# A change to a kernel

A Trainium2 kernel in Tile. Each change is traced through the code before it is run; then its result is given, and at the end why.

## The inputs

From the reference program:

~~~python
D_MODEL = 1024
BATCH = 1
SEQ = 1024
DEPTH = 2
MIX_WIDTH = D_MODEL
CONV_CH = MIX_WIDTH // 2
CONV_WIDTH = 31
SG_CH = MIX_WIDTH - CONV_CH
SG_HEADS = 4
SG_HEAD_DIM = SG_CH // SG_HEADS
SG_CHUNK = 128
IN_AB = 2 * CONV_CH + 2 * SG_CH
DIFF_HEAD_DIM = 64
DIFF_HEADS = D_MODEL // (2 * DIFF_HEAD_DIM)
Q_BLOCK = 128
N_BUCKETS = 32
MAX_DISTANCE = 128
D_FF = 4 * D_MODEL
N_EVEN = (DEPTH + 1) // 2
N_ODD = DEPTH // 2
RMS_EPS = 1e-6
LN_EPS = 1e-5
SUBLN_EPS = 1e-5
kernel_name = "hybrid_conv_gmlp_diffattn_adaln_encoder"
_drawn_inputs = setup_inputs
def setup_inputs(seed: int = 0) -> dict:
    key = jax.random.key(seed)
    ks = iter(jax.random.split(key, 40))
    nrm = lambda shape, s: jax.random.normal(next(ks), shape, jnp.float32) * s
    gain = lambda shape: 1.0 + nrm(shape, 0.02)
    D = D_MODEL
    return {
        "x": nrm((BATCH, SEQ, D), 1.0),
        "c": nrm((BATCH, D), 1.0),
        "mix_norm_g": gain((DEPTH, D)),
        "mix_mod_w": nrm((DEPTH, D, 3 * D), 0.5 * D ** -0.5),
        "mix_mod_b": nrm((DEPTH, 3 * D), 0.02),
        "ab_w_in": nrm((N_EVEN, D, IN_AB), D ** -0.5),
        "conv_w": nrm((N_EVEN, CONV_WIDTH, CONV_CH), CONV_WIDTH ** -0.5),
        "conv_b": nrm((N_EVEN, CONV_CH), 0.02),
        "conv_ln_g": gain((N_EVEN, CONV_CH)),
        "conv_ln_b": nrm((N_EVEN, CONV_CH), 0.02),
        "sg_ln_g": gain((N_EVEN, SG_CH)),
        "sg_ln_b": nrm((N_EVEN, SG_CH), 0.02),
        "sg_w": nrm((N_EVEN, SG_HEADS, SG_CHUNK, SG_CHUNK), SG_CHUNK ** -0.5),
        "sg_b": nrm((N_EVEN, SG_HEADS, SG_CHUNK), 0.02),
        "ab_w_out": nrm((N_EVEN, MIX_WIDTH, D), MIX_WIDTH ** -0.5),
        "attn_w_qkv": nrm((N_ODD, D, 3 * D), D ** -0.5),
        "lam_q1": nrm((N_ODD, DIFF_HEAD_DIM), 0.1),
        "lam_k1": nrm((N_ODD, DIFF_HEAD_DIM), 0.1),
        "lam_q2": nrm((N_ODD, DIFF_HEAD_DIM), 0.1),
        "lam_k2": nrm((N_ODD, DIFF_HEAD_DIM), 0.1),
        "subln_g": gain((N_ODD, 2 * DIFF_HEAD_DIM)),
        "attn_w_out": nrm((N_ODD, D, D), D ** -0.5),
        "rel_bias_table": nrm((N_BUCKETS, DIFF_HEADS), 0.2),
        "mlp_norm_g": gain((DEPTH, D)),
        "mlp_mod_w": nrm((DEPTH, D, 3 * D), 0.5 * D ** -0.5),
        "mlp_mod_b": nrm((DEPTH, 3 * D), 0.02),
        "mlp_w1": nrm((DEPTH, D, D_FF), D ** -0.5),
        "mlp_w2": nrm((DEPTH, D_FF, D), D_FF ** -0.5),
        "final_norm_g": gain((D,)),
    }
def setup_inputs(seed=0):
    import zlib
    import numpy as np
    out = dict(_drawn_inputs(seed))
    spreads = {}
    factors = {'mix_norm_g': 8.0,
     'conv_b': 64.0,
     'conv_ln_g': 64.0,
     'conv_ln_b': 64.0,
     'sg_ln_g': 8.0,
     'sg_ln_b': 8.0,
     'sg_b': 8.0,
     'lam_q1': 3.654,
     'lam_q2': 5.672,
     'lam_k2': 4.53,
     'subln_g': 64.0,
     'rel_bias_table': 28.517,
     'mlp_norm_g': 4.735,
     'final_norm_g': 7.55}
    for name, (base, spread) in spreads.items():
        noise = np.random.default_rng([zlib.crc32(name.encode()), seed]).standard_normal(out[name].shape)
        drawn = base * np.exp(spread * noise) if base else spread * noise
        out[name] = __import__('jax').numpy.asarray(drawn.astype(out[name].dtype))
    for name, factor in factors.items():
        out[name] = (out[name] * factor).astype(out[name].dtype)
    return out
~~~

## The kernel

This version passes the check below. Parts that the changes do not touch are left out, as marked.

~~~python
import math
from contextlib import ExitStack
import numpy as np
import concourse.bass as bass
import concourse.tile as tile
from concourse import mybir
from concourse._compat import with_exitstack
F32 = mybir.dt.float32
F32R = mybir.dt.float32r
AF = mybir.ActivationFunctionType
ALU = mybir.AluOpType
SB = bass.MemoryType.SB
PSUM = bass.MemoryType.PSUM
DRAM = bass.MemoryType.DRAM
P = 128
D = 1024
T = 1024
KT = D // P
C = 512
NC = T // C
H = 8
FF = 4096
NPH = 4
LAM_INIT = 0.8 - 0.6 * math.exp(-0.3)
RMS_EPS = 1e-6
LN_EPS = 1e-5
SUB_EPS = 1e-5
TAPS = 31
PAD = TAPS // 2
DVE_TAPS = 21
V_MIXG, V_MLPG, V_FING = 0, 16, 32
V_MODB = 40
V_CW = V_MODB + 96
V_CB = V_CW + 124
V_CLG, V_CLB = V_CB + 4, V_CB + 8
V_SLG, V_SLB = V_CB + 12, V_CB + 16
V_SUB = V_CB + 20
NV = V_SUB + 1
@with_exitstack
def trunk(ctx: ExitStack, tc: tile.TileContext, t_in, out):
    nc = tc.nc
    dve, act, pool, pe, sp = nc.vector, nc.scalar, nc.gpsimd, nc.tensor, nc.sync
    def f32(ap):
        return ap.bitcast(F32)
    def opened(**kw):
        return tc.tile_pool(reuse_waits="tile", **kw)
    const = ctx.enter_context(tc.tile_pool(name="const", bufs=1))
    dram = ctx.enter_context(tc.tile_pool(name="dram", bufs=1, space=DRAM))
    wp = ctx.enter_context(tc.tile_pool(name="wp", bufs=3))
    hp = ctx.enter_context(tc.tile_pool(name="hp", bufs=1))
    tmp = ctx.enter_context(tc.tile_pool(name="tmp", bufs=1))
    small = ctx.enter_context(tc.tile_pool(name="small", bufs=6))
    NOSYNC = mybir.DependencyInfo(mybir.DependencyClass.NoSync, mybir.DependencyReason.DATA)
    vec = const.tile([P, NV], F32, name="vec")
    mod = const.tile([P, 96], F32, name="mod")
    gA = const.tile([P, 32], F32, name="gA")
    ident = const.tile([P, P], F32, name="ident")
    ones_r = const.tile([P, P], F32R, name="ones_r")
    one = tmp.tile([P, P], F32, name="one", tag="sq", bufs=2)
# ... lines 60 to 62 left out
    eps_r = const.tile([P, 1], F32, name="eps_r")
    eps_l = const.tile([P, 1], F32, name="eps_l")
    pool.memset(eps_r, RMS_EPS)
    pool.memset(eps_l, LN_EPS)
    def load(dst, src):
        sp.dma_start(out=dst, in_=src)
    psb = []
    def bank():
        return psb[-1].tile([P, C], F32, name="ps", tag="mm")
    later = []
    def soon(fn, tiles=2):
        later.append([tiles, fn])
    def tick(n=1):
        for e in later:
            e[0] -= n
        while later and later[0][0] < 0:
            later.pop(0)[1]()
    def prep(src, own=None):
        raw = wp.tile([P, D], F32, name="raw", tag="raw", bufs=3)
        load(raw, src)
        hi = (own or wp).tile([P, D], F32R, name="whi", tag="whi", bufs=1 if own else 3)
        lo = (own or wp).tile([P, D], F32R, name="wlo", tag="wlo", bufs=1 if own else 3)
        act.copy(out=hi, in_=raw)
        pool.tensor_tensor(out=lo, in0=raw, in1=f32(hi), op=ALU.subtract)
        return hi, lo
    class Stream:
        def __init__(self, srcs, ahead=2):
            self.srcs, self.ahead, self.got, self.n = srcs, ahead, {}, 0
        def get(self, i):
            while self.n < min(len(self.srcs), i + 1 + self.ahead):
                self.got[self.n] = prep(self.srcs[self.n])
                self.n += 1
            return self.got[i]
    newest = [None]
    def mm3(ps, wh, wl, ah, al, first, last, resumed=False):
        pe.matmul(ps, wh, ah, start=first, stop=False, skip_group_check=resumed)
        pe.matmul(ps, wh, al, start=False, stop=False, skip_group_check=resumed)
        newest[0] = pe.matmul(ps, wl, ah, start=False, stop=last, skip_group_check=resumed)
    def kcol(k):
        return slice(k * P, (k + 1) * P)
    condp = ExitStack()
    cond = condp.enter_context(tc.tile_pool(name="cond", bufs=1, side="right"))
    cact = cond.tile([P, D], F32, name="cact")
    load(cact, bass.AP(t_in["c"].tensor, t_in["c"].offset, [[0, P], [1, D]]))
    csig = wp.tile([P, D], F32, name="raw", tag="raw", bufs=3)
    act.activation(out=csig, in_=cact, func=AF.Sigmoid)
    dve.tensor_tensor(out=cact, in0=cact, in1=csig, op=ALU.mult)
    def mod_unit(d, n, on_dve, after=None):
        raw = cond.tile([P, D], F32, name="mraw", tag="mraw", bufs=2)
        load(raw, t_in["modw"][d, n])
        acc = mod[:, d * 24 + n:d * 24 + n + 1]
        if on_dve:
            i = dve.tensor_tensor_reduce(out=raw, in0=raw, in1=cact, op0=ALU.mult, op1=ALU.add,
                                         scale=1.0, scalar=0.0, accum_out=acc)
        else:
            i = pool.tensor_tensor(out=raw, in0=raw, in1=cact, op=ALU.mult)
            act.activation(out=raw, in_=raw, func=AF.Copy, accum_out=acc)
        if after is not None:
            tc.add_manual_dep(i.ins, after.ins.name, NOSYNC, reason="in the background")
    G_COL = [V_MIXG, V_MLPG, V_MIXG + 8, V_MLPG + 8]
    def mod_fin(d, n0, n1):
        cols = slice(d * 24 + n0, d * 24 + n1)
        vb = slice(V_MODB + d * 24 + n0, V_MODB + d * 24 + n1)
        dve.tensor_tensor(out=mod[:, cols], in0=mod[:, cols], in1=vec[:, vb], op=ALU.add)
        if 8 <= n0 < 16:
            a, b = n0 - 8, n1 - 8
            dve.scalar_tensor_tensor(out=gA[:, d * 8 + a:d * 8 + b], in0=mod[:, cols], scalar=1.0,
                                     in1=vec[:, G_COL[d] + a:G_COL[d] + b], op0=ALU.add, op1=ALU.mult)
    def shift(d, m):
        return mod[:, d * 24 + m:d * 24 + m + 1]
    def gate(d, m):
        return mod[:, d * 24 + 16 + m:d * 24 + 17 + m]
    def gcol(d, m):
        return gA[:, d * 8 + m:d * 8 + m + 1]
    def vcol(v):
        return vec[:, v:v + 1]
    background = []
    def bg(n=1):
        for _ in range(n):
            if background:
                background.pop(0)()
    def queue_mod(d, groups, after=None):
        for n0 in groups:
            for n in range(n0, n0 + 8):
                on_dve = d != 1 or n % 2 == 0
                background.append(lambda d=d, n=n, on_dve=on_dve: mod_unit(d, n, on_dve, after or newest[0]))
            background.append(lambda d=d, n0=n0: mod_fin(d, n0, n0 + 8))
    def pin(after):
        t = act.preload_act_table_set("natural_log_exp_and_others")
        tc.add_manual_dep(t.ins, after.ins.name, NOSYNC, reason="table load")
        return t
    def rstd_of(ps, n, eps_t, width=C, after=None):
        v = tmp.tile([P, C], F32, name="v", tag="ht", bufs=3)[:, :width]
        dve.tensor_scalar(out=v, in0=ps, scalar1=1.0 / n, scalar2=eps_t, op0=ALU.mult, op1=ALU.add)
        return newton(v, ps, 1.0 / n, eps_t, width, after)
    def newton(v, src, scale, bias, width=C, after=None):
        ln = tmp.tile([P, C], F32, name="ln", tag="ln")[:, :width]
# ... lines 160 to 163 left out
        r = tmp.tile([P, C], F32, name="r", tag="r", bufs=2)[:, :width]
# ... lines 165 to 170 left out
    class Norm:
        def __init__(self, on_pe=False):
            self.on_pe = on_pe
            self.s, self.n, self.rstd, self.last = {}, {}, {}, {}
        def add(self, c, xt, width=C):
            n = self.n[c] = self.n.get(c, 0) + 1
            sq = tmp.tile([P, C], F32, name="sq", tag="sq", bufs=2)[:, :width]
# ... lines 178 to 184 left out
            elif n == 2:
                ss = tmp.tile([P, C], F32, name="ss", tag="ss", bufs=2)[:, :width]
# ... lines 187 to 190 left out
        def fin(self, c, width=C, pinned=False):
            if not self.on_pe:
                ps = bank()[:, :width]
                self.last[c] = pe.matmul(ps, ones, self.s[c], start=True, stop=True)
                self.s[c] = ps
            self.rstd[c] = rstd_of(self.s[c], D, eps_r, width, self.last[c] if pinned else None)
        def h(self, c, m, xt, d):
            t = tmp.tile([P, C], F32, name="ht", tag="ht", bufs=3)
            dve.scalar_tensor_tensor(out=t, in0=xt, scalar=gcol(d, m), in1=self.rstd[c], op0=ALU.mult, op1=ALU.mult)
            if d % 2:
                hf = hp.tile([P, C], F32, name="hf", tag="h", bufs=32)
                act.activation(out=hf, in_=t, func=AF.Identity, bias=shift(d, m))
                return hf
            hh = hp.tile([P, C], F32R, name="hh", tag="h", bufs=32)
            hl = hp.tile([P, C], F32R, name="hl", tag="h", bufs=32)
            if m % 2 and d > 1:
                act.activation(out=t, in_=t, func=AF.Identity, bias=shift(d, m))
                act.copy(out=hh, in_=t)
# ... lines 209 to 213 left out
    def split(out_h, out_l, src, lo_eng=None):
        act.copy(out=out_h, in_=src)
        (lo_eng or dve).tensor_tensor(out=out_l, in0=src, in1=f32(out_h), op=ALU.subtract)
    def open_x():
        st = ExitStack()
        xp = st.enter_context(opened(name="xp", bufs=1, side="right"))
        return st, [[xp.tile([P, C], F32, name=f"x{m}_{c}") for c in range(NC)] for m in range(KT)]
# ... lines 221 to 225 left out
    def upd(ps, d, m, c, xin=None):
        xo = x[m][c]
        dve.scalar_tensor_tensor(out=xo, in0=ps, scalar=gate(d, m), in1=xo if xin is None else xin,
                                 op0=ALU.mult, op1=ALU.add)
    def gemm(ps, w, acts, ks, c, first=True, last=True):
        wh, wl = w
        for k in ks:
            mm3(ps, wh[:, kcol(k)], wl[:, kcol(k)], acts[k][c][0], acts[k][c][1],
                first and k == ks[0], last and k == ks[-1])
    ks8 = list(range(KT))
    def project(get_w, acts, order, d, dn, pinned=False, part=None):
# ... lines 237 to 259 left out
        for g in groups:
            w = [get_w(m) for m in g]
            for c in range(NC):
                if g[0] == 5 and c == 1:
                    for m in range(5):
                        nrm.add(1, x[m][1])
                for m, wm in zip(g, w):
                    tick()
                    ps = bank()
                    gemm(ps, wm, acts, order, c)
# ... lines 270 to 272 left out
                if g[0] == 5:
                    def ready(c=c):
                        nrm.fin(c, pinned=pinned and c == 0)
                        for m in range(KT):
                            hn[m][c] = nrm.h(c, m, x[m][c], dn)
                    soon(ready)
        return hn
    with opened(name="mix", bufs=1) as mp, opened(name="mixps", bufs=8, space=PSUM) as psum:
# ... lines 281 to 287 left out
        def stripes(name):
            return Stream([t_in[name][i] for i in range(4)], ahead=1)
# ... lines 290 to 303 left out
            def part(m, c, kk):
                ws = slice((kk % 2) * C + m * P, (kk % 2) * C + (m + 1) * P)
                mm3(gps[m][c], wh[:, ws], wl[:, ws], h[kk][c][0], h[kk][c][1], kk == 0, kk == KT - 1)
# ... lines 307 to 317 left out
        sgw = mp.tile([P, 512], F32, name="sgw")
        sgb = mp.tile([P, 4, P], F32, name="sgb")
# ... lines 320 to 323 left out
        tb = small.tile([32, H], F32, name="tb", tag="tb", bufs=1)
        load(tb, t_in["tbl"])
        oh = [mp.tile([32, T], F32, name="oh", tag="pr", bufs=2) for _ in range(2)]
# ... lines 327 to 329 left out
        def glu(i, c, pg, pv):
            if c == 0:
                a = mp.tile([P, T + 2 * PAD], F32, name="ap", tag="ap", bufs=4)
                pool.memset(a[:, 0:PAD], 0.0)
                pool.memset(a[:, PAD + T:], 0.0)
                padded.append(a)
            sg = tmp.tile([P, C], F32, name="sg", tag="ht", bufs=3)
            act.activation(out=sg, in_=pg, func=AF.Sigmoid)
            dve.tensor_tensor(out=padded[i][:, PAD + c * C:PAD + (c + 1) * C], in0=pv, in1=sg, op=ALU.mult)
# ... lines 339 to 341 left out
        tsp = dram.tile([H, 2048], F32, name="tsp")
        tsr = [dram.tile([P, 2048], F32, name=f"tsr{j}") for j in range(2)]
        for j in range(4):
# ... lines 345 to 347 left out
            trow = tmp.tile([H, C], F32, name="trow", tag="sq", bufs=2)
            act.activation(out=trow, in_=ps[0:H, :], func=AF.Copy, scale=-1.0)
            load(tsp[:, js], trow)
        lv = tmp.tile([P, 4, 64], F32, name="lv", tag="ss", bufs=2)
        load(lv.rearrange("p a b -> p (a b)"), bass.AP(t_in["lam"].tensor, t_in["lam"].offset, [[0, P], [1, 256]]))
        ls = small.tile([P, 2], F32, name="ls", tag="ls", bufs=1)
        nlam = const.tile([P, 1], F32, name="nlam")
# ... lines 355 to 359 left out
        subg = const.tile([P, 1], F32, name="subg")
# ... lines 361 to 382 left out
        mv = small.tile([P, 8, 2], F32, name="mv", tag="mv", bufs=1)
        vr = small.tile([P, 8], F32, name="vr", tag="vr", bufs=1)
        for t in range(8):
            g = mrp.tile([P, C], F32, name="vg", tag="vg", bufs=8)
            act.activation(out=g, in_=vps[t], func=AF.Gelu)
            st6 = small.tile([P, 6], F32, name="st6", tag="st6", bufs=2)
# ... lines 389 to 393 left out
        vv = small.tile([P, 8], F32, name="vv", tag="vv", bufs=1)
        vt = small.tile([P, 8], F32, name="vt", tag="vt", bufs=1)
# ... lines 396 to 409 left out
        def gating(g):
            for c in range(NC):
                pm = bank()
                for n in range(4):
                    pe.matmul(pm[:, n * P:(n + 1) * P], vg[c * 4 + n][:, g * P:(g + 1) * P],
                              sgw[:, g * P:(g + 1) * P], start=n == 0, stop=n == 3)
                tt = tmp.tile([P, C], F32, name="tt", tag="ht", bufs=3)
                dve.scalar_tensor_tensor(
                    out=tt.rearrange("p (n q) -> p n q", q=P), in0=pm.rearrange("p (n q) -> p n q", q=P),
                    scalar=vcol(V_SLG + g), in1=sgb[:, g:g + 1, :].broadcast_to([P, 4, P]),
                    op0=ALU.mult, op1=ALU.add)
                dve.tensor_tensor(out=zs[g][c], in0=zs[g][c], in1=tt, op=ALU.mult)
        for g in range(4):
            w = wu.get(g)
            us = []
            for c in range(NC):
                pu = bank()
                gemm(pu, w, h, ks8, c)
                u = mrp.tile([P, C], F32, name="u", tag="u", bufs=8)
# ... lines 429 to 436 left out
        def htile():
            return (hp.tile([P, C], F32R, name="zh", tag="h", bufs=32),
                    hp.tile([P, C], F32R, name="zl", tag="h", bufs=32))
# ... lines 440 to 449 left out
        def project_half(half, c, i):
            w = wu.get(4 + 4 * (1 - half) + i)
            for m in (2 * (i % 4), 2 * (i % 4) + 1):
                tick()
                ps = bank()
                for k in range(4):
                    ws = kcol((m % 2) * 4 + k)
                    mm3(ps, w[0][:, ws], w[1][:, ws], *z[4 * half + k][c], k == 0, k == 3)
                upd(ps, 0, m, c)
                if half == 0:
                    nrm.add(c, x[m][c])
# ... lines 461 to 463 left out
        for i in range(4):
            a = padded[i]
            a0 = mp.tile([P, T], F32, name="a0", tag="cv", bufs=6)
            a1 = mp.tile([P, T], F32, name="a1", tag="cv", bufs=6)
            def cw(w):
                return vcol(V_CW + w * 4 + i)
            act.activation(out=a1, in_=a[:, DVE_TAPS:DVE_TAPS + T], func=AF.Copy, scale=cw(DVE_TAPS))
            for w in range(DVE_TAPS + 1, TAPS):
                pr = mp.tile([P, T], F32, name="pr", tag="pr", bufs=2)
                act.activation(out=pr, in_=a[:, w:w + T], func=AF.Copy, scale=cw(w))
                conv_end = pool.tensor_tensor(out=a1, in0=a1, in1=pr, op=ALU.add)
            dve.tensor_scalar(out=a0, in0=a[:, 0:T], scalar1=cw(0), scalar2=vcol(V_CB + i), op0=ALU.mult, op1=ALU.add)
            for w in range(1, DVE_TAPS):
                dve.scalar_tensor_tensor(out=a0, in0=a[:, w:w + T], scalar=cw(w), in1=a0, op0=ALU.mult, op1=ALU.add)
            dve.tensor_tensor(out=a0, in0=a0, in1=a1, op=ALU.add)
            acc.append(a0)
        queue_mod(1, [8, 0], conv_end)
        queue_mod(1, [16])
        bg(18)
        rs = []
        for c in range(NC):
            cs = slice(c * C, (c + 1) * C)
            pmean = bank()
            for i in range(4):
                pe.matmul(pmean, ones, acc[i][:, cs], start=i == 0, stop=i == 3)
            pvar = bank()
            for i in range(4):
                y = acc[i][:, cs]
                dve.scalar_tensor_tensor(out=y, in0=pmean, scalar=-1.0 / 512, in1=y, op0=ALU.mult, op1=ALU.add)
                sq = tmp.tile([P, C], F32, name="sq", tag="sq", bufs=2)
                act.activation(out=sq, in_=y, func=AF.Square)
                last = pe.matmul(pvar, ones, sq, start=i == 0, stop=i == 3)
            rs.append(rstd_of(pvar, 512, eps_l, after=last if c == 0 else None))
        for c in range(NC):
            cs = slice(c * C, (c + 1) * C)
            for i in range(4):
                y = acc[i][:, cs]
                dve.tensor_tensor(out=y, in0=y, in1=rs[c], op=ALU.mult)
                sg = tmp.tile([P, C], F32, name="sg", tag="ht", bufs=3)
                act.activation(out=sg, in_=y, func=AF.Sigmoid, scale=vcol(V_CLG + i), bias=vcol(V_CLB + i))
                dve.tensor_scalar(out=y, in0=y, scalar1=vcol(V_CLG + i), scalar2=vcol(V_CLB + i),
                                  op0=ALU.mult, op1=ALU.add)
                dve.tensor_tensor(out=y, in0=y, in1=sg, op=ALU.mult)
                z[i][c] = htile()
                split(*z[i][c], y)
        for i in range(4):
            for c in range(NC):
                project_half(1, c, i)
        h = [[None] * NC for _ in range(KT)]
        for c, seq in ((0, (0, 1, 2, 3)), (1, (3, 2, 1, 4))):
            for i in seq:
                project_half(0, c, i)
            def ready(c=c):
                nrm.fin(c, pinned=c == 0)
                for m in range(KT):
                    h[m][c] = nrm.h(c, m, x[m][c], 1)
            soon(ready)
    UP = ("X1", "Z", "Y1", "X2", "Y2", "X3", "X4")
    DOWN = ("X1", "Y1", "X2", "Y2", "X3", "Z", "X4")
    LAST_USE = {"Y2": 0, "X3": 2, "X4": 3}
    def mlp(l, d, nxt):
        with opened(name="mlp", bufs=1) as mp, opened(name="mlpps", bufs=4, space=PSUM) as psum:
            psb.append(psum)
            nrm = Norm()
            f = [[hp.tile([P, C], F32, name="f", tag="h", bufs=32) for c in range(NC)] for m in range(KT)]
            tt = [mp.tile([P, C], F32, name=f"t{k}") for k in range(4)]
            raw = {}
            def fetch(g, q):
                if g == 2 * NPH:
                    return
                for u in range(2):
                    if q == 0 or (q, u) == (1, 0):
                        t = wp.tile([P, D], F32, name="raw", tag="raw", bufs=3)
                    else:
                        t = mp.tile([P, D], F32, name="raw", tag=f"raw{q}{u}")
                    load(t, t_in["wm"][l, g, q, u])
                    raw[g, q, u] = t
            def left(g, p, u):
                a11, a12, a21, a22 = (raw[g, q, u] for q in range(4))
                src = {"X1": a11, "Z": a12, "Y1": a21, "X2": a21, "Y2": a11, "X3": a21, "X4": a22}[p]
                eng = pool if g == 0 else dve
                if p == "Y1":
                    eng.tensor_tensor(out=a21, in0=a21, in1=a22, op=ALU.add)
                elif p == "X2":
                    eng.tensor_tensor(out=a21, in0=a21, in1=a11, op=ALU.subtract)
                elif p == "Y2":
                    eng.tensor_tensor(out=a11, in0=a12, in1=a21, op=ALU.subtract)
                elif p == "X3":
                    eng.tensor_tensor(out=a21, in0=a22, in1=a21, op=ALU.subtract)
                hi = wp.tile([P, D], F32R, name="whi", tag="whi", bufs=3)
                lo = wp.tile([P, D], F32R, name="wlo", tag="wlo", bufs=3)
                split(hi, lo, src, pool)
                return hi, lo
            def right(g, p, k, c1):
                b = h if g % 2 == 0 else f
                b11, b12, b21, b22 = b[k][c1], b[k][1 - c1], b[4 + k][c1], b[4 + k][1 - c1]
                t = tt[k] if g % 2 == 0 else b12
                hi = mp.tile([P, C], F32R, name="bhi", tag="b", bufs=12)
                lo = mp.tile([P, C], F32R, name="blo", tag="b", bufs=12)
                src = {"X1": b11, "Z": b21, "Y1": t, "X2": t, "Y2": b22, "X4": t}.get(p)
                if p == "Y1":
                    dve.tensor_tensor(out=t, in0=b12, in1=b11, op=ALU.subtract)
                elif p == "X2":
                    dve.tensor_tensor(out=t, in0=b22, in1=t, op=ALU.subtract)
                elif p == "X3":
                    src = tmp.tile([P, C], F32, name="t3", tag="ht", bufs=3)
                    dve.tensor_tensor(out=src, in0=t, in1=b11, op=ALU.subtract)
                elif p == "X4":
                    dve.tensor_tensor(out=t, in0=b21, in1=t, op=ALU.subtract)
                split(hi, lo, src)
                return hi, lo
            def relu2(t, src):
                dve.scalar_tensor_tensor(out=t, in0=src, scalar=0.0, in1=src, op0=ALU.max, op1=ALU.mult)
            def up_done(p, i, ps):
                (c11, c12), (c21, c22) = f[i], f[4 + i]
                if p in ("X1", "Y1", "X2"):
                    act.copy(out={"X1": c11, "Y1": c22, "X2": c12}[p], in_=ps)
                elif p == "X4":
                    act.activation(out=c21, in_=ps, func=AF.Relu)
                    act.activation(out=c21, in_=c21, func=AF.Square)
                else:
                    t = {"Z": c11, "Y2": c12, "X3": c22}[p]
                    dve.tensor_tensor(out=t, in0=ps, in1=t, op=ALU.add)
                    relu2(t, t)
            def down_done(p, i, ps, c1):
                m = i if p in ("X1", "Z", "X2", "Y2") else 4 + i
                c = c1 if p in ("X1", "Z", "X4") else 1 - c1
                dve.scalar_tensor_tensor(out=x[m][c], in0=ps, scalar=gate(d, m), in1=x[m][c],
                                         op0=ALU.mult, op1=ALU.add)
            steps = [(g, p) for g in range(2 * NPH) for p in (DOWN if g % 2 else UP)]
            def c1_of(g):
                return 1 if g == 2 * NPH - 1 else 0
            for q in range(4):
                fetch(0, q)
            lw = {(0, u): left(0, "X1", u) for u in range(2)}
            rw = {(0, k): right(0, "X1", k, 0) for k in range(4)}
            banks = {}
            for j, (g, p) in enumerate(steps):
                c1 = c1_of(g)
                if j == 1:
                    with tc.high_priority(offset=200):
                        tick(9)
                ahead = steps[j + 1] if j + 1 < len(steps) else None
                def prep_left(u):
                    if ahead:
                        lw[j + 1, u] = left(*ahead, u)
                        if u == 1:
                            gn, pn = ahead
                            if pn in LAST_USE:
                                fetch(gn + 1, LAST_USE[pn])
                            if pn == ("Z" if gn % 2 else "Y2"):
                                fetch(gn + 1, 1)
                def prep_right(k):
                    if ahead:
                        rw[j + 1, k] = right(*ahead, k, c1_of(ahead[0]))
                for u in range(2):
                    tick()
                    pair = (2 * u, 2 * u + 1)
                    if p in ("X1", "Y1", "Z"):
                        for i in pair:
                            banks[p[0], i] = psum.tile([P, C], F32, name="ps", tag="X" if p == "X1" else "mm")
                    for k in range(4):
                        for i in pair:
                            ws = slice((i % 2) * C + k * P, (i % 2) * C + (k + 1) * P)
                            wh, wl = lw[j, u]
                            mm3(banks[p[0], i], wh[:, ws], wl[:, ws], *rw[j, k],
                                k == 0 and p in ("X1", "Y1", "Z"), k == 3, p not in ("X1", "Y1", "Z"))
                        if k == 0:
                            prep_left(u)
                        elif k < 3:
                            prep_right(2 * u + k - 1)
                    for i in pair:
                        if g % 2 == 0:
                            up_done(p, i, banks[p[0], i])
                        else:
                            down_done(p, i, banks[p[0], i], c1)
                            if g == 2 * NPH - 1 and p in ("Y2", "X3", "Z", "X4"):
                                m = i if p in ("Y2", "Z") else 4 + i
                                c = 0 if p in ("Y2", "X3") else 1
                                nrm.add(c, x[m][c])
                if g == 2 * NPH - 1 and p in ("X3", "X4"):
                    soon(lambda c=0 if p == "X3" else 1: nxt(nrm, (c, None)))
                bg(2 if 1 < j < 7 else j > 6)
            if l == 1:
                tick(9)
    queue_mod(2, [8, 0, 16])
    queue_mod(3, [8, 0, 16])
    xsp = dram.tile([KT, NC, P, C], F32, name="xsp")
    def xs(m, sub):
        t = x[m][sub[0]]
        return t if sub[1] is None else t[:, sub[1] * 256:sub[1] * 256 + 256]
    def to_attn(nrm, sub):
        c = sub[0]
        nrm.fin(c)
        if c == 0:
            bg(100)
        for m in range(KT):
            h[m][c] = nrm.h(c, m, x[m][c], 2)
            load(xsp[m, c], x[m][c])
    to_attn.parts = ((0, None), (1, None))
    mlp(0, 1, to_attn)
    osp = dram.tile([H, 2, P, T], F32, name="osp")
    sed = dram.tile([H, NC, 4, P], F32, name="sed")
    ast = ctx.enter_context(ExitStack())
    ap = ast.enter_context(opened(name="at", bufs=1))
    atps = ctx.enter_context(ExitStack())
    psum = atps.enter_context(opened(name="atps", bufs=2, space=PSUM))
    psb.append(psum)
    if True:
        ws = Stream([t_in["wqkv"][m] for hd in range(H) for m in (8 + hd, hd, 16 + hd)], ahead=1)
        SC = -(64 ** -0.5)
        QUOTA = [(2, 5, 0, 0), (2, 5, 0, 0), (2, 3, 0, 0), (2, 4, 0, 0), (2, 3, 0, 0), (2, 4, 0, 0), (2, 3, 0, 0), (2, 4, 0, 0)]
        UNITS = (((0, 0), (1, 0), (2, 0), (0, 1), (1, 1), (2, 1)), ((0, 0), (0, 1), (1, 0), (2, 0), (1, 1), (2, 1)))
        def qkv(hd):
            K = [ap.tile([P, T], F32R, name=f"K{j}", tag="K", bufs=4) for j in range(2)]
            Vh = ap.tile([P, KT, P], F32R, name="Vh", tag="V", bufs=4)
            Vl = ap.tile([P, KT, P], F32R, name="Vl", tag="V", bufs=4)
            Q = [None] * NC
            res = (K, Q, Vh, Vl)
            yield res
            for which, c in UNITS[hd > 0]:
                cs = slice(c * C, (c + 1) * C)
                wh, wl = ws.get(3 * hd + which)
                tick()
                ps = bank()
                for k in range(KT):
                    mm3(ps, wh[:, kcol(k)], wl[:, kcol(k)], h[k][c][0], h[k][c][1], k == 0, k == KT - 1)
                    if k < KT - 1:
                        yield None
                with tc.high_priority(offset=300):
                    if which == 0:
                        act.copy(out=K[0][0:64, cs], in_=ps[0:64])
                        act.copy(out=K[1][64:128, cs], in_=ps[64:128])
                        dve.tensor_tensor(out=K[0][64:128, cs], in0=ps[0:64], in1=f32(K[0][0:64, cs]), op=ALU.subtract)
                        dve.tensor_tensor(out=K[1][0:64, cs], in0=ps[64:128], in1=f32(K[1][64:128, cs]), op=ALU.subtract)
                    elif which == 1:
                        qs = [ap.tile([P, C], F32R, name="Q", tag="Q", bufs=10) for _ in range(4)]
                        Q[c] = qs
                        act.activation(out=qs[0][0:64], in_=ps[0:64], func=AF.Copy, scale=SC)
                        act.activation(out=qs[2][64:128], in_=ps[64:128], func=AF.Copy, scale=SC)
                        dve.scalar_tensor_tensor(out=qs[1][0:64], in0=ps[0:64], scalar=SC, in1=f32(qs[0][0:64]),
                                                 op0=ALU.mult, op1=ALU.subtract)
                        dve.scalar_tensor_tensor(out=qs[3][64:128], in0=ps[64:128], scalar=SC, in1=f32(qs[2][64:128]),
                                                 op0=ALU.mult, op1=ALU.subtract)
                        for q in (0, 1):
                            load(f32(qs[q][64:128]), f32(qs[q][0:64]))
                            load(f32(qs[2 + q][0:64]), f32(qs[2 + q][64:128]))
                    else:
                        vT = tmp.tile([P, C], F32, name="vT", tag="ss", bufs=2)
                        act.copy(out=vT, in_=ps)
                        pt = bank()
                        for n in range(4):
                            pe.transpose(pt[:, n * P:(n + 1) * P], vT[:, n * P:(n + 1) * P], ident)
                        vs = slice(c * 4, c * 4 + 4)
                        split(Vh[:, vs, :].rearrange("p a b -> p (a b)"), Vl[:, vs, :].rearrange("p a b -> p (a b)"), pt)
                yield None
        class Head:
            def __init__(self, hd, K, Q, Vh, Vl):
                self.hd, self.K, self.Q, self.V = hd, K, Q, (Vh, Vl)
                self.B = apr.tile([P, 1920], F32, name="B", tag="B", bufs=2)
                src, rep = tsp[hd:hd + 1, :], tsr[hd % 2]
                load(rep, bass.AP(src.tensor, src.offset, [[0, P], [1, 2048]]))
                load(self.B, bass.AP(rep.tensor, rep.offset + 127, [[2047, P], [1, 1920]]))
            def softmax(self, qb, fill=None, between=0):
                c, qs = qb // 4, slice((qb % 4) * P, (qb % 4 + 1) * P)
                win = self.B[:, 896 - P * qb:896 - P * qb + T]
                E, s = [], small.tile([P, 2], F32, name="s", tag="s")
                for j in range(2):
                    if j and fill:
                        fill(between)
                    S = psum.tile([P, T], F32, name="S", tag="S", bufs=2)
                    for n in range(NC):
                        sl = slice(n * C, (n + 1) * C)
                        pe.matmul(S[:, sl], self.Q[c][2 * j][:, qs], self.K[j][:, sl], start=True, stop=False)
                        pe.matmul(S[:, sl], self.Q[c][2 * j + 1][:, qs], self.K[j][:, sl], start=False, stop=True)
                    L = apr.tile([P, T], F32, name="L", tag="E", bufs=4)
                    mn = small.tile([P, 1], F32, name="mn", tag="mn")
                    dve.tensor_tensor_reduce(out=L, in0=S, in1=win, op0=ALU.add, op1=ALU.min, scale=1.0,
                                             scalar=3e38, accum_out=mn)
                    act.activation(out=L, in_=L, func=AF.Exp, bias=mn, scale=-1.0, accum_out=s[:, j:j + 1])
                    E.append(L)
                if qb % 4 == 0:
                    self.se = small.tile([P, 4], F32, name="se", tag="se", bufs=3)
                r = small.tile([P, 1], F32, name="rs", tag="rs")
                dve.reciprocal(out=r, in_=s[:, 1:2])
                dve.scalar_tensor_tensor(out=r, in0=r, scalar=nlam, in1=s[:, 0:1], op0=ALU.mult, op1=ALU.mult)
                dve.scalar_tensor_tensor(out=E[0], in0=E[1], scalar=r, in1=E[0], op0=ALU.mult, op1=ALU.add)
                dve.scalar_tensor_tensor(out=self.se[:, qb % 4:qb % 4 + 1], in0=s[:, 0:1], scalar=SUB_EPS, in1=s[:, 0:1],
                                         op0=ALU.mult, op1=ALU.mult)
                if qb % 4 == 3:
                    load(sed[self.hd, c].rearrange("n p -> p n"), self.se)
                self.E = E[0]
            def turn(self, qb, E):
                if qb % 2 == 0:
                    self.A = [apr.tile([P, KT, 256], F32R, name="AT", tag=f"AT{i}", bufs=1) for i in range(2)]
                pt = psum.tile([P, KT, P], F32, name="pt", tag="T", bufs=1)
                for k in range(KT):
                    pe.transpose(pt[:, k, :], E[:, kcol(k)], ident)
                us = slice((qb % 2) * P, (qb % 2 + 1) * P)
                split(self.A[0][:, :, us], self.A[1][:, :, us], pt)
            def values(self, qb):
                c, pr = qb // 4, (qb % 4) // 2
                if pr == 0:
                    self.osb = tmp.tile([P, C], F32, name="osb", tag="ss", bufs=2)
                (Vh, Vl), (Ah, Al) = self.V, self.A
                po = bank()
                for k in range(KT):
                    pe.matmul(po[:, 0:256], Vh[:, k, :], Ah[:, k, :], start=k == 0, stop=False)
                    pe.matmul(po[:, 0:256], Vh[:, k, :], Al[:, k, :], start=False, stop=False)
                    pe.matmul(po[:, 0:256], Vl[:, k, :], Ah[:, k, :], start=False, stop=k == KT - 1)
                osb = self.osb
                act.copy(out=osb[:, pr * 256:(pr + 1) * 256], in_=po[:, 0:256])
                if pr == 1:
                    soon(lambda: self.norm(c, osb), 1)
            def norm(self, c, osb):
                hd = self.hd
                sq = tmp.tile([P, C], F32, name="sq", tag="sq", bufs=2)
                act.activation(out=sq, in_=osb, func=AF.Square)
                ps = bank()
                pe.matmul(ps, ones, sq, start=True, stop=True)
                w = tmp.tile([P, C], F32, name="w", tag="sq", bufs=2)
                load(w, bass.AP(sed.tensor, sed[hd, c].offset, [[0, P], [1, C]]))
                v = tmp.tile([P, C], F32, name="v", tag="ht", bufs=3)
                dve.scalar_tensor_tensor(out=v, in0=ps, scalar=1.0 / P, in1=w, op0=ALU.mult, op1=ALU.add)
                r = newton(v, v, 1.0, 0.0)
                dve.scalar_tensor_tensor(out=osb, in0=osb, scalar=subg, in1=r, op0=ALU.mult, op1=ALU.mult)
                if hd == H - 1:
                    o[hd][c] = (hp.tile([P, C], F32R, name="oh", tag="h", bufs=32),
                                hp.tile([P, C], F32R, name="ol", tag="h", bufs=32))
                    split(*o[hd][c], osb)
                else:
                    oh = tmp.tile([P, C], F32R, name="oh", tag="ht", bufs=3)
                    ol = tmp.tile([P, C], F32R, name="ol", tag="ht", bufs=3)
                    split(oh, ol, osb, pool)
                    load(osp[hd, 0][:, c * C:(c + 1) * C], f32(oh))
                    load(osp[hd, 1][:, c * C:(c + 1) * C], f32(ol))
        o = [[None] * NC for _ in range(H)]
        mid = []
        def early():
            yield None
            tick(9)
            for hd in range(H - 1):
                for c in range(NC):
                    th = hp.tile([P, C], F32R, name="th", tag="h", bufs=32)
                    tl = hp.tile([P, C], F32R, name="tl", tag="h", bufs=32)
                    load(f32(th), osp[hd, 0][:, c * C:(c + 1) * C])
                    load(f32(tl), osp[hd, 1][:, c * C:(c + 1) * C])
                    o[hd][c] = (th, tl)
            for m in range(4):
                t = ap.tile([P, T], F32, name="xm", tag="K" if m < 2 else "V", bufs=4)
                for c in range(NC):
                    load(t[:, c * C:(c + 1) * C], xsp[m, c])
                mid.append([t[:, 0:C], t[:, C:T]])
            for m in range(4):
                w = wo.get(m)
                for c in range(NC):
                    ps = bank()
                    for k in ks8[:-1]:
                        gemm(ps, w, o, [k], c, k == 0, k == KT - 2)
                        if k < KT - 2:
                            yield None
                    dve.scalar_tensor_tensor(out=mid[m][c], in0=ps, scalar=gate(2, m), in1=mid[m][c],
                                             op0=ALU.mult, op1=ALU.add)
                    yield None
        wo = Stream([t_in["wo1"][m] for m in range(KT)], ahead=0)
        gen = qkv(0)
        cur = next(gen)
        for _ in gen:
            pass
        tick(9)
        xst.close()
        condp.close()
        atr = ctx.enter_context(ExitStack())
        apr = atr.enter_context(opened(name="atr", bufs=1, side="right"))
        head = Head(0, *cur)
        head.softmax(0)
        for hd in range(H):
            last = hd + 1 == H
            gen = early() if last else qkv(hd + 1)
            nxt = next(gen)
            prev = None
            def fill(n):
                for _ in range(n):
                    next(gen, None)
            for qb in range(8):
                E = head.E
                n = QUOTA[qb]
                if qb < 7:
                    head.softmax(qb + 1, fill, n[0])
                elif not last:
                    new = Head(hd + 1, *nxt)
                    new.softmax(0, fill, n[0])
                fill(n[1])
                if prev is not None:
                    tick()
                    head.values(prev)
                    prev = None
                fill(n[2] + last)
                head.turn(qb, E)
                fill(n[3])
                if qb % 2:
                    prev = qb
            for _ in gen:
                pass
            tick()
            head.values(prev)
            head = new
        tick(9)
    atr.close()
    atps.close()
    xst, x = open_x()
    for c in range(NC):
        for m in range(4, KT):
            load(x[m][c], xsp[m, c])
    with opened(name="wops", bufs=8, space=PSUM) as psum:
        psb.append(psum)
        raw = wp.tile([P, 4, P], F32, name="raw", tag="raw", bufs=3)
        for m in range(4):
            load(raw[:, m, :], t_in["wo1"][m][:, kcol(KT - 1)])
        w7h = wp.tile([P, 4 * P], F32R, name="whi", tag="whi", bufs=3)
        w7l = wp.tile([P, 4 * P], F32R, name="wlo", tag="wlo", bufs=3)
        split(w7h, w7l, raw.rearrange("p a b -> p (a b)"), pool)
        h = project(wo.get, o, ks8, 2, 3, part=(mid, (w7h, w7l)))
    ast.close()
    def to_out(nrm, sub):
        c, half = sub
        key, w = (c, C) if half is None else (sub, 256)
        nrm.fin(key, w)
        t0 = c * C + (half or 0) * 256
        for m in range(KT):
            o = xs(m, sub)
            dve.scalar_tensor_tensor(out=o, in0=o, scalar=vcol(V_FING + m), in1=nrm.rstd[key],
                                     op0=ALU.mult, op1=ALU.mult)
            load(out[m][:, t0:t0 + w], o)
    to_out.parts = ((0, None), (1, 0), (1, 1))
    mlp(1, 3, to_out)
    xst.close()
def _units(w):
    k, m = w.shape
    return w.reshape(k // 1024, 8, P, m // P, P).transpose(3, 0, 2, 1, 4).reshape(m // P, k // 1024, P, 1024)
def _cols(v):
    return v.reshape(-1, P).T
def _stripes(w):
    return w.reshape(4, 2, P, 512).transpose(0, 2, 1, 3).reshape(4, P, 1024)
def _onehot():
    r = np.arange(-(T - 1), T)
    n = np.abs(r)
    big = 7 + sum((n >= t).astype(int) for t in (8, 12, 16, 23, 32, 46, 64, 91))
    b = np.where(r > 0, 16, 0) + np.where(n < 8, n, np.minimum(big, 15))
    o = np.zeros((32, 2048), np.float32)
    o[b, np.arange(2 * T - 1)] = 1.0
    return o
def _layout(i):
    a = {k: np.asarray(v) for k, v in i.items()}
    cw = a["conv_w"][0]
    vec = [_cols(a["mix_norm_g"]), _cols(a["mlp_norm_g"]), _cols(a["final_norm_g"])]
    for l in range(2):
        vec += [_cols(a["mix_mod_b"][l]), _cols(a["mlp_mod_b"][l])]
    vec += [_cols(cw.reshape(-1)), _cols(a["conv_b"][0]), _cols(a["conv_ln_g"][0]), _cols(a["conv_ln_b"][0]),
            _cols(a["sg_ln_g"][0]), _cols(a["sg_ln_b"][0]), _cols(a["subln_g"][0])]
    w_in = a["ab_w_in"][0]
    mods = [a["mix_mod_w"][0], a["mlp_mod_w"][0], a["mix_mod_w"][1], a["mlp_mod_w"][1]]
    w1 = a["mlp_w1"].reshape(2, 2, 4, P, NPH, 2, 2, 2, P)
    w2 = a["mlp_w2"].reshape(2, NPH, 2, 4, P, 2, 2, 2, P)
    wm = np.stack([w1.transpose(0, 4, 5, 1, 6, 3, 7, 2, 8), w2.transpose(0, 1, 5, 2, 6, 4, 7, 3, 8)], axis=2)
    wo0 = a["ab_w_out"][0].reshape(2, 4, P, 4, 2, P)
    return {
        "xT": a["x"][0].T.reshape(KT, P, T),
        "c": a["c"],
        "modw": np.stack([m.T.reshape(24, P, D) for m in mods]),
        "vec": np.concatenate(vec, axis=1),
        "wa": _units(w_in[:, :1536])[:, 0],
        "wg": _stripes(np.concatenate([w_in[:, 512:640], w_in[:, :128], w_in[:, 640:768], w_in[:, 128:256]], axis=1)),
        "wv": _stripes(w_in[:, 1536:]),
        "wo0": wo0.transpose(0, 3, 2, 4, 1, 5).reshape(8, P, 1024),
        "wqkv": _units(a["attn_w_qkv"][0])[:, 0],
        "wo1": _units(a["attn_w_out"][0])[:, 0],
        "wm": wm.reshape(2, 2 * NPH, 4, 2, P, 1024),
        "sgw": a["sg_w"][0].transpose(2, 0, 1).reshape(P, 512),
        "sgb": a["sg_b"][0].reshape(1, 512),
        "lam": np.concatenate([a["lam_q1"], a["lam_k1"], a["lam_q2"], a["lam_k2"]], axis=0).reshape(1, 256),
        "tbl": a["rel_bias_table"],
        "onehot": _onehot(),
        "ident": np.eye(P, dtype=np.float32),
    }
def kernel(**inputs):
    import concourse.bacc as _bacc
    from concourse.bass_utils import run_bass_kernel_spmd as _run
    nc = _bacc.Bacc("TRN2", target_bir_lowering=False, num_devices=1, dynamic_dma_scratch_size=1024)
    arrays, t_in = {}, {}
    for name, v in _layout(inputs).items():
        v = np.ascontiguousarray(v)
        arrays["in_" + name] = v
        t_in[name] = nc.dram_tensor("in_" + name, v.shape, mybir.dt.from_np(v.dtype), kind="ExternalInput").ap()
    out = nc.dram_tensor("out_T", (KT, P, T), F32, kind="ExternalOutput").ap()
    with tile.TileContext(nc, schedule_with_timeline_sim=True) as tc:
        trunk(tc, t_in, out)
    r = _run(nc, [arrays], core_ids=[0])
    got = r.results[0]["out_T"]
    return np.ascontiguousarray(got.reshape(D, T).T).reshape(1, T, D)
~~~

## The check

Each version is built for the chip and then run in the instruction-level simulator with its race detector on. The run must end, and the outputs must be finite and agree with the reference within bounds. A version can fail by a data race, a semaphore race, a deadlock, NaN or inf, wrong values, a read of memory that it has not written, or a refusal by the build. The simulator fills memory that was never written with NaN and refuses most reads of bytes that still belong to an earlier tile. Tile gives a tile its slot at its first write; tiles of one tag take their slots in the order in which the code first writes them, while other ready work may be reordered; a deadlock over slots is found when the kernel is built. The race detector takes semaphore waits and drains, with what follows from them, as order. Queue order serves between TensorE's matmuls and transposes, except in the row-tile case below; on another engine it does not order a compute instruction's write after an earlier compute instruction's read, whatever the distance. It also counts as data races, when nothing orders them, two engines on one PSUM bank and 32-partition quadrant, reads included; two matmuls from different row tiles of one tiling mode into one bank and quadrant; and two Pool instructions in which different Q7 cores both read or both write the same 16 partitions, the cores being counted from each operand's start partition. A wait on an engine's compute instruction covers its earlier compute instructions. Most reads of SBUF or PSUM bytes last written under another tensor's name are refused, padding included.

## Change 1, to the kernel above

~~~diff
--- before.py
+++ after.py
@@ -672,7 +672,7 @@
     if True:
         ws = Stream([t_in["wqkv"][m] for hd in range(H) for m in (8 + hd, hd, 16 + hd)], ahead=1)
         SC = -(64 ** -0.5)
-        QUOTA = [(2, 5, 0, 0), (2, 5, 0, 0), (2, 3, 0, 0), (2, 4, 0, 0), (2, 3, 0, 0), (2, 4, 0, 0), (2, 3, 0, 0), (2, 4, 0, 0)]
+        QUOTA = [(2, 3, 0, 0), (2, 4, 0, 0), (2, 3, 0, 0), (2, 4, 0, 0), (2, 3, 0, 0), (2, 4, 0, 0), (2, 3, 0, 0), (2, 4, 0, 0)]
         UNITS = (((0, 0), (1, 0), (2, 0), (0, 1), (1, 1), (2, 1)), ((0, 0), (0, 1), (1, 0), (2, 0), (1, 1), (2, 1)))
         def qkv(hd):
             K = [ap.tile([P, T], F32R, name=f"K{j}", tag="K", bufs=4) for j in range(2)]
@@ -801,14 +801,15 @@
         mid = []
         def early():
             yield None
-            tick(9)
-            for hd in range(H - 1):
-                for c in range(NC):
-                    th = hp.tile([P, C], F32R, name="th", tag="h", bufs=32)
-                    tl = hp.tile([P, C], F32R, name="tl", tag="h", bufs=32)
-                    load(f32(th), osp[hd, 0][:, c * C:(c + 1) * C])
-                    load(f32(tl), osp[hd, 1][:, c * C:(c + 1) * C])
-                    o[hd][c] = (th, tl)
+            def fetch(hd, c):
+                th = hp.tile([P, C], F32R, name="th", tag="h", bufs=32)
+                tl = hp.tile([P, C], F32R, name="tl", tag="h", bufs=32)
+                load(f32(th), osp[hd, 0][:, c * C:(c + 1) * C])
+                load(f32(tl), osp[hd, 1][:, c * C:(c + 1) * C])
+                o[hd][c] = (th, tl)
+            for c in range(NC):
+                for hd in range(H - 2):
+                    fetch(hd, c)
             for m in range(4):
                 t = ap.tile([P, T], F32, name="xm", tag="K" if m < 2 else "V", bufs=4)
                 for c in range(NC):
@@ -819,6 +820,9 @@
                 for c in range(NC):
                     ps = bank()
                     for k in ks8[:-1]:
+                        if m == 0 and k == KT - 2:
+                            tick(9)
+                            fetch(k, c)
                         gemm(ps, w, o, [k], c, k == 0, k == KT - 2)
                         if k < KT - 2:
                             yield None
@@ -837,11 +841,11 @@
         apr = atr.enter_context(opened(name="atr", bufs=1, side="right"))
         head = Head(0, *cur)
         head.softmax(0)
+        prev = None
         for hd in range(H):
             last = hd + 1 == H
             gen = early() if last else qkv(hd + 1)
             nxt = next(gen)
-            prev = None
             def fill(n):
                 for _ in range(n):
                     next(gen, None)
@@ -856,18 +860,18 @@
                 fill(n[1])
                 if prev is not None:
                     tick()
-                    head.values(prev)
+                    prev[0].values(prev[1])
                     prev = None
                 fill(n[2] + last)
                 head.turn(qb, E)
                 fill(n[3])
                 if qb % 2:
-                    prev = qb
+                    prev = head, qb
             for _ in gen:
                 pass
-            tick()
-            head.values(prev)
             head = new
+        tick()
+        prev[0].values(prev[1])
         tick(9)
     atr.close()
     atps.close()
~~~

### Trace

1. The hunks, in order.
   - `QUOTA`: the first two entries fall from (2,5) to (2,3) and (2,4). This moves qkv/early steps later relative to softmax, turn and values (tags K, V, Q, mm, ss).
   - `early()`: the opening `tick(9)` goes; `fetch(hd, c)` is a local helper; only heads 0..5 are fetched at once (tag h, `osp`).
   - The m == 0 loop: `tick(9)` and `fetch(k, c)` come before the k = 6 gemm.
   - `prev = None` moves outside the head loop.
   - `prev` becomes a pair `(head, qb)`. The tail `tick()` and `values` run once, after all heads, so values(7) of a head runs inside the next head's qb = 0.

2. Generator counts. `qkv` yields `res`, then 8 times per unit: seven times in the k loop and once after the copies. That is 48 nexts, with unit u finished at next 8(u+1). The new quotas sum to 5+6+5+6+5+6+5+6 = 44, and `for _ in gen: pass` runs the last four. Running totals after qb 0..7 are 5, 11, 16, 22, 27, 33, 38, 44.

3. Does `new.softmax(0, ...)` at qb = 7 still find its operands? It reads `self.Q[0]` and all columns of K. In `UNITS[1]` the first three units are (0,0), (0,1), (1,0), finished at next 24, and 38 have run. `Q` is the shared list that the generator fills. `Q[1]` of the new head is set at next 40 and needed only by softmax(4). The lower quota is enough.

4. Slots under the new pace. Q has 10 slots. The new head's `Q[0]` (four tiles) is written at next 24, in softmax(5) at qb = 4, while the current head's `Q[0]` was last read by softmax(3) at qb = 2. The new `Q[1]` comes at next 40, inside qb = 7, after softmax(7) at qb = 6. K of head hd+2 is written from next 8 of iteration hd+1, when K of hd has no reader left. V of hd+2 is written at next 32, while the deferred values(7) of hd comes after 5 nexts. For the middle heads every last read precedes the reuse in code.

5. The deferred `prev[0].values(prev[1])`. At iteration hd+1, qb = 0: softmax(1) with two nexts, three more nexts, `tick()`, values(7) of the old head, then `head.turn(0, E)`. Tags AT0 and AT1 have one slot each. The old head's A is held on its own object and read by values; the new head's first AT write is in the later `turn`. Could the new turn take the slot first? Its allocation waits for the release, which depends on all accessors, and values needs nothing from that turn. No cycle.

6. Tag ss, two slots: `osb` for c = 1 is first written at values(5), qb = 6, and lives across vT of unit (2,1) at next 48. Those are two tiles. The next ss tile is the new head's `osb` at values(1), qb = 2. `soon(..., 1)` is set at qb = 0; the unit start at next 9 takes it to 0; the `tick()` at qb = 2 takes it to -1 and emits `norm` before that values(1). For c = 0: values(3) at qb = 4, unit tick at next 33, `tick()` at qb = 6, so norm is emitted before the new `osb` of values(5). Two slots suffice.

7. Does `fetch` read `osp` before it is written? Heads 0..5: head 5's values(7) ran in iteration 6 at qb = 0 and its norm at qb = 2, so every `osp` write is emitted before iteration 7. Head 6, c = 0: norm at its qb = 6. Head 6, c = 1: values(7) comes in iteration 7, qb = 0, after early's next 5. Then `fill(n[2] + last)` makes 6. Each accumulation in early spends one next on each of k = 0..5 and one on k = 6. So `tick(9)` at k = 6, c = 0 falls in next 7, at qb = 1, after that values call. It takes the entry from 1 to -8 and emits the norm. `fetch(6, 1)` falls in next 14, at qb = 2, after it. The `osp` DRAM tile is tracked, so each load waits for its store.

8. The norm now runs with early's `ps` open. Tag mm has two banks: ps(0,0) in one, po of values(7) in the other, then norm's `ps` once po is copied out. Norm depends on `osb`, not on ps(0,0), and slots come from a free pool. Closed: nothing there needs a third bank. A separate bank also means that its `start=True` leaves the open sum's written-bits alone; the Trainium skill's PSUM page limits that clearing to the accessed bank and quadrants.

9. Tag h, 32 slots: 24 tiles from the first fetches, 4 for head 6, and 4 from head 7's norms make 32. The older h tiles were last read in `qkv(7)`, drained in iteration 6. Norm of head 7, c = 0, comes after the final loop's `tick()`, well after both `fetch(6, c)`. `o[6][c]` is set immediately before the gemm with `[k]`, k = 6, and later m reuse it.

10. Tag V in `early` is the sharp place. `t = ap.tile(..., tag="K" if m < 2 else "V", bufs=4)` is first written at early's next 1, inside softmax(1) of head 7. V's four slots are Vh6, Vl6, Vh7, Vl7. Vh6 and Vl6 are still to be read by head 6's values(7), which the code issues after next 5. The K slots of head 6 are free. So the loads of xm 2 and 3 must wait for instructions issued later in code. Is there a cycle?

11. Follow what values(7) needs: Vh6, Vl6, AT from turn(7), the live `osb`, and a bank of mm. In tag order that bank follows the first write of ps(0,0). That write needs `wo.get(0)` (tags raw, whi, wlo, older users done) and `o[0][0]` (tag h, step 9). None needs xm 2 or 3. The raw load sits behind the xm loads in code on SP, but here tag raw and tags K and V carry no order between them and ready work may be reordered, so it can pass them. The first reader of `mid[2]` is the update after m = 2's matmuls, and ps(0,0)'s own release needs only `mid[0]`, in a K slot. The releases run values(7) → Vh6, Vl6 → xm 2, 3 → update of m = 2, with no way back. This costs a delay, not a deadlock. A release depends on all accessors, so values(7) cannot read overwritten bytes.

12. End of the loops. At hd = 7 `head = new` is head 7 itself, and `prev` is (head 7, 7). `tick()` emits norm for c = 0 (soon at qb = 4, one tick at qb = 6), values(7) follows, and the last `tick(9)` emits norm for c = 1, filling `o[7][1]` before `project`. Early's 56 nexts exceed 42 + 8 (at qb = 7 of the last head no softmax runs, so its two nexts are missing), and the drain completes them. At hd = 0, `prev` is None at first, so nothing is called early.

13. The left-out bodies (newton, project) keep their calls and arguments; nothing rests on them. Arithmetic, operands and engines are unchanged, and no tile is larger. Weighing: no race, stale read or changed sum appeared. The riskiest new access is head 6's `prev[0].values(prev[1])`, reading V after xm was requested in the same tag. It is closed by the accessor-based release and by `if m == 0 and k == KT - 2:`, which holds head 6's fetch until after it. The remaining doubt is a slot deadlock at build if the blocked xm load held up the raw load behind it. The forecast is a pass.

Verdict before the run: it passes the check (chance of passing: 77 in 100).

### Result

The version passed the check.

## Why change 1 passed

A near version produced NaN or inf:

~~~text
NonfiniteError: osp_7732 has 65536 nan elements, 100%
~~~

From that version to this one:

~~~diff
--- before.py
+++ after.py
@@ -822,4 +822,5 @@
                     for k in ks8[:-1]:
                         if m == 0 and k == KT - 2:
+                            tick(9)
                             fetch(k, c)
                         gemm(ps, w, o, [k], c, k == 0, k == KT - 2)
~~~

The place most easily broken is the reload of head 6's second column half. Its `osp` store is emitted only by `norm`, which `values` defers with `soon(..., 1)`. After the change, head 6's values(7) is emitted in iteration 7 at qb = 0. The loop's own ticks would then emit `norm` only at qb = 4 (qb = 2 takes the entry from 1 to 0, qb = 4 to -1). `fetch(6, 1)` falls in early's next 14: qb = 0 gives 2+3+1 = 6 nexts, qb = 1 gives 7, so the 14th is inside softmax(3) at qb = 2.

`tick(9)` before the k = 6 fetch, first met in next 7, takes the entry to -8, so the store is in the program before the load.

The near version lacks only that line. Its message counts 65536 NaN elements, which is 128 × 512, one column half; likely `osp[6, 0]` at c = 1, since c = 0 was normed at qb = 6 of iteration 6. The deciding rule comes from the code and the check: a load emitted before its store has no write to depend on, and memory never written holds NaN. Before the change, values(7) closed each iteration and `early` opened with `tick(9)`, which gave the same order.

On a chip. No chip run of this version is shown, and a pass in the simulator leaves that open.

The trace in hindsight. The forecast was right. Step 7 decided it: it counts nexts 7 and 14, takes the entry "from 1 to -8", and places the norm before `fetch(6, 1)`; the near version confirms that line. Recounted numbers hold: 44 and 48 nexts, 24+4+4 = 32 h tiles, 56 against 42+8 = 50. The tick counts of step 6 hold only while `qkv` runs: `early` has no unit tick, so head 7's norm for c = 0 comes after values(5), at the `tick()` behind the loop, as step 12 says; two slots still suffice. Step 13 ranks the V-slot read as riskiest, where the near version shows the `tick(9)` to matter. It is wrong to count the `if` among what closes that read: the `if` has no part in the V slots, and the near version has it too. Step 11 rules a slot deadlock out if the raw load can pass the waiting xm loads, and step 13 keeps that as the remaining doubt; the build's success settles that no deadlock was found. Step 13 rests on nothing from left-out lines.

To carry over. When a producer is moved past a loop boundary and its store is emitted by a deferred-call counter, count the ticks to the reload by hand and find the line that flushes the counter before the load is emitted.
